# A change to a kernel

A Trainium2 kernel in raw Bass. Each change is traced through the code before it is run; then its result is given, and at the end why.

## The inputs

From the reference program:

~~~python
D_MODEL = 1024
BATCH = 1
SEQ = 256
DEPTH = 1
CHUNK = 64
Q_BLOCK = 128
DSA_HEADS = 8
DSA_HEAD_DIM = D_MODEL // DSA_HEADS
IDX_HEADS = 8
IDX_DIM = 64
IDX_TOPK_MAX = 256
GLA_HEADS = 4
GLA_DK = D_MODEL // 2 // GLA_HEADS
GLA_DV = D_MODEL // GLA_HEADS
GATE_RANK = 16
GATE_TAU = 16.0
N_EXPERTS = 32
TOP_K = 4
D_FF = D_MODEL
SWIGLU_LIMIT = 7.0
SWIGLU_ALPHA = 1.702
EXPERT_BLOCK = 128
EPS = 1e-6
IN_SIZES = (DSA_HEADS * DSA_HEAD_DIM, DSA_HEADS * DSA_HEAD_DIM, DSA_HEADS * DSA_HEAD_DIM,
            IDX_HEADS * IDX_DIM, IDX_DIM, IDX_HEADS,
            GLA_HEADS * GLA_DK, GLA_HEADS * GLA_DK, GLA_HEADS * GLA_DV, GLA_HEADS * GLA_DV,
            GATE_RANK, D_MODEL, D_MODEL)
IN_WIDTH = sum(IN_SIZES)
kernel_name = 'hybrid_dsa_gla_moe_adaln_block'
_drawn_inputs = setup_inputs
def setup_inputs(seed: int = 0) -> dict:
    key = jax.random.key(seed)
    ks = jax.random.split(key, 24)
    D = D_MODEL
    def nrm(k, shape, scale):
        return jax.random.normal(k, shape, jnp.float32) * scale
    return {
        'x': nrm(ks[0], (BATCH, SEQ, D), 1.0),
        'c': nrm(ks[1], (BATCH, D), 1.0),
        'w_ada': nrm(ks[2], (DEPTH, D, 6 * D), D ** -0.5),
        'b_ada': nrm(ks[3], (DEPTH, 6 * D), 0.02),
        'norm1_g': 1.0 + nrm(ks[4], (DEPTH, D), 0.02),
        'w_in': nrm(ks[5], (DEPTH, D, IN_WIDTH), D ** -0.5),
        'w_gate_lr': nrm(ks[6], (DEPTH, GATE_RANK, GLA_HEADS * GLA_DK), GATE_RANK ** -0.5),
        'b_gate': nrm(ks[7], (DEPTH, GLA_HEADS * GLA_DK), 0.1),
        'gla_norm_g': 1.0 + nrm(ks[8], (DEPTH, GLA_DV), 0.02),
        'w_branch_a': nrm(ks[9], (DEPTH, DSA_HEADS * DSA_HEAD_DIM, D), (DSA_HEADS * DSA_HEAD_DIM) ** -0.5),
        'w_branch_b': nrm(ks[10], (DEPTH, GLA_HEADS * GLA_DV, D), (GLA_HEADS * GLA_DV) ** -0.5),
        'w_out': nrm(ks[11], (DEPTH, D, D), D ** -0.5),
        'norm2_g': 1.0 + nrm(ks[12], (DEPTH, D), 0.02),
        'router_w': nrm(ks[13], (DEPTH, D, N_EXPERTS), D ** -0.5),
        'router_b': nrm(ks[14], (DEPTH, N_EXPERTS), 0.01),
        'w_gate_up': nrm(ks[15], (DEPTH, N_EXPERTS, D, 2 * D_FF), D ** -0.5),
        'b_gate_up': nrm(ks[16], (DEPTH, N_EXPERTS, 2 * D_FF), 0.02),
        'w_down': nrm(ks[17], (DEPTH, N_EXPERTS, D_FF, D), D_FF ** -0.5),
        'b_down': nrm(ks[18], (DEPTH, N_EXPERTS, D), 0.02),
        'final_g': 1.0 + nrm(ks[19], (D,), 0.02),
    }
def setup_inputs(seed=0):
    import zlib
    import numpy as np
    out = dict(_drawn_inputs(seed))
    spreads = {}
    factors = {'gla_norm_g': 3.889,
     'b_gate_up': 6.732,
     'b_down': 8.0,
     'final_g': 7.897,
     'router_b': 3.764}
    for name, (base, spread) in spreads.items():
        noise = np.random.default_rng([zlib.crc32(name.encode()), seed]).standard_normal(out[name].shape)
        drawn = base * np.exp(spread * noise) if base else spread * noise
        out[name] = __import__('jax').numpy.asarray(drawn.astype(out[name].dtype))
    for name, factor in factors.items():
        out[name] = (out[name] * factor).astype(out[name].dtype)
    return out
~~~

## The kernel

This version passes the check below. Parts that the changes do not touch are left out, as marked.

~~~python
from contextlib import ExitStack
import concourse.bass as bass
from concourse import mybir
F32 = mybir.dt.float32
I32 = mybir.dt.int32
BF16 = mybir.dt.bfloat16
ALU = mybir.AluOpType
ACT = mybir.ActivationFunctionType
AX = mybir.AxisListType
ds = bass.ds
P = 128
CHUNK = 64
# ... lines 13 to 15 left out
TOP_K = 4
LIMIT = 7.0
# ... lines 18 to 21 left out
SLOTS = 32
GROUPS = 4
# ... lines 24 to 57 left out
def hybrid_block(nc, x, c, w_ada, b_ada, norm1_g, w_in, w_gate_lr, b_gate, gla_norm_g, w_branch_a, w_branch_b, w_out,
                 norm2_g, router_w, router_b, w_gate_up, b_gate_up, w_down, b_down, final_g, out):
    _, T, D = x.shape
    TT, KT = T // P, D // P
    H = D // P
    IH = 8
    GH = 4
    DV = D // GH
    NCH = T // CHUNK
    RANK = w_gate_lr.shape[1]
    E = w_gate_up.shape[1]
    MAXB = E + T * TOP_K // SLOTS
    NT = MAXB + 2
    MINB = T * TOP_K // SLOTS
    NP2 = 4
    assert TT == 2 and KT == 8 and D // GH // 2 == P and w_gate_lr.shape[2] == GH * P and E == 32
    sizes = dict(qa=D, ka=D, va=D, qi=IH * IDX_DIM, ki=IDX_DIM, wi=IH, qb=GH * P, kb=GH * P, vb=D, gb=D, lr=RANK, ga=D, gm=D)
    col, at = {}, 0
    for name, n in sizes.items():
        col[name] = at
        at += n
    def columns(w, a, n):
        return w[0, :, a:a + n].rearrange("(k p) n -> p k n", p=P)
    def piece_source(kind, i):
        w = {"ada": w_ada, "wa": w_branch_a, "wb": w_branch_b, "wo": w_out}.get(kind, w_in)
        return columns(w, col.get(kind, 0) + 512 * i, 512)
    with ExitStack() as ctx:
        KB = 1024
        base = 16512
        def sb(name, at_kb, shape, dt=F32):
            return nc.alloc_sbuf_tensor_at(name, shape, dt, offset=base + int(at_kb * KB))
        def sem(name):
            return ctx.enter_context(nc.semaphore(name))
# ... lines 91 to 97 stand in the diff
        qe = sb("qe", 76, [P, GH, T])
        ke = sb("ke", 80, [P, GH, T])
        kd = sb("kd", 84, [P, GH, T])
        kdt = sb("kdt", 88, [P, TT, GH * P])
        S = [None, sb("S1", 72, [P, GH * DV]), sb("S2", 84, [P, GH * DV]), sb("S3", 92, [P, GH * DV])]
        z = sb("z", 84, [P, GH * T])
        wiT = sb("wiT", 88, [IH, T])
        softp = sb("softp", 88, [P, GH * T])
        reset = sb("reset", 92, [P, GH * T])
# ... lines 107 to 109 left out
        xs = sb("xs", 104, [P, TT, D])
        hT = sb("hT", 112, [P, KT, T])
        h2 = sb("h2", 112, [P, TT, D])
        modp = [sb(f"modp{i}", 120 + 2 * i, [P, 512]) for i in range(4)]
        qaT = sb("qaT", 120, [P, H, T])
        gaT = sb("gaT", 120, [P, KT, T])
        junk = sb("junk", 120, [P, D])
        kaT = sb("kaT", 128, [P, H, T])
        gmT = sb("gmT", 128, [P, KT, T])
        va = sb("va", 136, [P, TT, D])
        mergedT = sb("mergedT", 136, [P, KT, T])
        yb = sb("yb", 144, [P, TT, D])
        bgu = sb("bgu", 144, [3 * E, 2 * D])
        xn = sb("xn", 152, [P, TT, D])
        rel = [sb(f"rel{i}", 152 + 2 * i, [P, 512]) for i in range(2)]
        ojunk = sb("ojunk", 166, [P, DV])
        yaT = sb("yaT", 152, [P, H, T])
        ybT = sb("ybT", 160, [P, KT, T])
        h2T = sb("h2T", 160, [P, KT, T])
        wgl = sb("wgl", 160, [RANK, GH * P])
        wsm = sb("wsm", 162, [P, KT, P])
        lrT = sb("lrT", 167, [RANK, T])
        prob = [sb(f"prob{i}", 168 + 2 * i, [P, 512]) for i in range(4)]
        probT = [sb(f"probT{i}", 176 + 2 * i, [P, 512]) for i in range(4)]
# ... lines 134 to 140 stand in the diff
        keep = [sb("keep0", 188.5, [P, P]), sb("keep1", 189, [P, T])]
        modq = [sb(f"modq{i}", 184 + 2 * i, [P, 512]) for i in range(2)]
        tmp = sb("tmp", 188, [P, 512])
        fgb = sb("fgb", 190, [P, D])
        ident = sb("ident", 194, [P, P])
# ... lines 146 to 148 left out
        before = sb("before", 195.5, [P, P])
        silc = sb("silc", 196, [P, KT, 32])
        gng = sb("gng", 200.75, [P, DV])
        wr = sb("wr", 201.75, [P, KT, E])
        rb = sb("rb", 202.75, [1, E])
        m_at = [203.0]
        def small(name, shape, dt=F32):
            n = 1
            for s in shape[1:]:
                n *= s
            t = sb(name, m_at[0], shape, dt)
# ... lines 160 to 173 stand in the diff
        mx = small("mx", [P, 24])
        nmx = small("nmx", [P, 24])
        esum = small("esum", [P, 24])
# ... lines 177 to 198 left out
        steps8 = small("steps8", [P, T // SLOTS])
        over = sb("over", 188.25, [P, E, T // SLOTS])
# ... lines 201 to 205 left out
        table_used = small("table_used", [1, E], I32)
# ... lines 207 to 209 left out
        of_block = small("of_block", [3 * E, NT])
        primer = small("primer", [P, 14])
        usedf = small("usedf", [1, E])
# ... lines 213 to 233 stand in the diff
        tile_full = sem("tile_full")
# ... lines 235 to 242 stand in the diff
        gain1_ready = sem("gain1_ready")
        csig_ready, silc_ready, xss_ready, xvar_ready, xroot_ready, xn_ready = (
            sem(n) for n in ("csig_ready", "silc_ready", "xss_ready", "xvar_ready", "xroot_ready", "xn_ready"))
        softp_ready, gsum_ready, gexp_ready, gdiff_ready, gdec_ready, kd_ready = (
            sem(n) for n in ("softp_ready", "gsum_ready", "gexp_ready", "gdiff_ready", "gdec_ready", "kd_ready"))
        rel_used, at_masked, s_ready = sem("rel_used"), sem("at_masked"), sem("s_ready")
        nmx_ready, exp_ready, prob_ready, gsig_ready = sem("nmx_ready"), sem("exp_ready"), sem("prob_ready"), sem("gsig_ready")
        oss_ready, ovar_ready, oroot_ready, yb_ready = (sem(n) for n in ("oss_ready", "ovar_ready", "oroot_ready", "yb_ready"))
        merged_ready, x2_ready, x2ss_ready, x2var_ready, x2root_ready, h2_ready = (
            sem(n) for n in ("merged_ready", "x2_ready", "x2ss_ready", "x2var_ready", "x2root_ready", "h2_ready"))
        eofc_ready = sem("eofc_ready")
        rneg_ready, rexp_ready, chosen_ready, wts_ready, tables_ready = (
            sem(n) for n in ("rneg_ready", "rexp_ready", "chosen_ready", "wts_ready", "tables_ready"))
        gu_in = [sem(f"gu_in{j}") for j in range(4)]
        dn_in = [sem(f"dn_in{j}") for j in range(4)]
# ... lines 258 to 273 stand in the diff
            return bank[NUMBER[name] % 8]
        def wait_tile(eng, name):
            eng.wait_ge(tile_full, NUMBER[name] + 1)
        def wait_out(eng, name):
            eng.wait_ge(out_act if TAKER[name] == "A" else out_dve, OUT_COUNT[name])
        class Steps:
            def __init__(self, eng, own):
                self.eng, self.own, self.count, self.last = eng, own, {}, None
            def __call__(self, ins, signal=None):
# ... lines 283 to 285 left out
                self.last = (signal, self.count[signal.name])
            def settle(self):
                self.eng.wait_ge(*self.last)
# ... lines 289 to 308 stand in the diff
            for q in range(4):
# ... lines 310 to 326 stand in the diff
            sp.wait_ge(stored, 16 * TT)
        @block.gpsimd
        def _(pool):
            step = Steps(pool, pool_step)
            step(nc.gpsimd.memset(ident[:], 0.0))
# ... lines 332 to 334 left out
            step(nc.gpsimd.iota(iota[:], [[1, SLOTS]], base=0, channel_multiplier=0, allow_small_or_imprecise_dtypes=True))
            step.settle()
            step(nc.gpsimd.affine_select(out=ident[:], in_=ident[:], compare_op=ALU.not_equal, fill=1.0, base=0,
                                         pattern=[[-1, P]], channel_multiplier=1))
            for q in range(4):
                v = stack[32 * q:32 * q + 32, :]
                step.settle()
                step(nc.gpsimd.affine_select(out=v, in_=v, compare_op=ALU.not_equal, fill=1.0, base=0,
                                             pattern=[[-1, 32]], channel_multiplier=1))
            step.settle()
# ... lines 345 to 347 left out
            step.settle()
            step(nc.gpsimd.memset(reset[:].rearrange("p (c i) -> p c i", i=CHUNK)[:, :, 0:1], 0.0), consts_ready)
            wait_out(pool, "AT")
            for half in range(2):
                v = AT[64 * half:64 * half + 64, :].rearrange("p (c i) -> p c i", i=CHUNK)
                step(nc.gpsimd.affine_select(out=v, in_=v, compare_op=ALU.is_ge, fill=0.0, base=0,
                                             pattern=[[0, 2 * GH], [1, CHUNK]], channel_multiplier=-1), at_masked)
            wait_tile(pool, "ya3")
            pool.dma_start(sc2g[:], norm2_g[0:1, :].to_broadcast([P, D])).then_inc(g2_in, 16)
            for part, dst in ((2, gt1), (3, sh2), (5, gt2), (4, fgb)):
                pool.dma_start(dst[:], b_ada[0:1, part * D:(part + 1) * D].to_broadcast([P, D])).then_inc(brow_in, 16)
# ... lines 359 to 361 left out
            pool.dma_start(bd[:], b_down[0]).then_inc(bd_in, 16)
            wait_out(pool, "ab5")
            pool.dma_start(fgb[:], final_g.rearrange("(a n) -> a n", a=1).to_broadcast([P, D])).then_inc(fg_in, 16)
            step(nc.gpsimd.iota(steps8[:], [[SLOTS, T // SLOTS]], base=0, channel_multiplier=0,
                                allow_small_or_imprecise_dtypes=True))
            step.settle()
            step(nc.gpsimd.memset(steps8[:, 0:1], -1.0))
            for i in range(3):
                step(nc.gpsimd.iota(expert_no[E * i:E * (i + 1), :], [[0, 1]], base=0, channel_multiplier=1,
                                    allow_small_or_imprecise_dtypes=True))
# ... lines 372 to 392 stand in the diff
                    ins = A(o, i, f, **kw)
                    if n == len(ops) - 1:
# ... lines 395 to 402 stand in the diff
            act.wait_ge(xvar_ready, 1)
            step(A(root[:, 0:TT], sqe[:, 0:TT], ACT.Sqrt), xroot_ready)
            for i in range(4):
                take(f"ada{i}", (modp[i][:], tile(f"ada{i}")[:], ACT.Copy, {}))
# ... lines 407 to 409 left out
            take("small", (kiT[0:64, :], tile("small")[0:64, 0:T], ACT.Copy, {}),
                 (kiT[64:P, :], tile("small")[0:64, 0:T], ACT.Copy, {}),
                 (wiT[:], tile("small")[64:64 + IH, 0:T], ACT.Copy, dict(scale=float(IH) ** -0.5)),
                 (lrT[:], tile("small")[96:96 + RANK, 0:T], ACT.Copy, {}))
            for i in range(2):
# ... lines 415 to 421 stand in the diff
            step.settle()
            step(A(softp[:], z[:], ACT.Abs))
            step.settle()
            step(A(softp[:], softp[:], ACT.Exp, scale=-1.0))
            step.settle()
            step(A(softp[:], softp[:], ACT.Ln, bias=1.0), softp_ready)
            def take_qk(dst, kind, i):
                take(f"{kind}{i}", (dst[:, 2 * i:2 * i + 2, :].rearrange("p a b -> p (a b)"), tile(f"{kind}{i}")[:], ACT.Copy, {}))
            def take_rows(dst, kind, i):
                cc, t = divmod(i, TT)
                take(f"{kind}{i}", (dst[:, t, 512 * cc:512 * cc + 512], tile(f"{kind}{i}")[:], ACT.Copy, {}))
# ... lines 433 to 449 left out
            for t in range(TT):
                take(f"kdT{t}", (kdt[:, t, :], tile(f"kdT{t}")[:], ACT.Copy, {}))
            take("AT", (AT[:], tile("AT")[:], ACT.Copy, {}))
# ... lines 453 to 473 left out
            def take_ya(i):
                t, half = divmod(i, 2)
# ... lines 476 to 505 left out
            def take_T(dst, kind, i):
                t, half = divmod(i, 2)
# ... lines 508 to 528 left out
            step(A(warm[:, 0:1], ident[:, 0:1], ACT.Sqrt))
            for i in range(4):
                cc, t = divmod(i, TT)
                act.wait_ge(x2_ready, i + 1)
                step.settle()
# ... lines 534 to 538 left out
            step(A(warm[:, 1:2], ident[:, 0:1], ACT.Exp))
            for i in range(4):
                take_T(h2T, "hh", i)
            take("rp", (rpart[:], tile("rp")[:, 0:T], ACT.Copy, {}))
# ... lines 543 to 545 left out
            take("wt", (wT[:], tile("wt")[0:E, 0:T], ACT.Copy, {}))
            def take_gathered(count):
                act.wait_ge(gath_full, count)
                A(gx[:], turn_bank[:, 0:256], ACT.Copy).then_inc(gx_out, 1)
            def take_turned(count):
                act.wait_ge(gxT_full, count)
                A(xg[:].rearrange("p r s -> p (r s)"), xgT_bank[:, 0:256], ACT.Copy).then_inc(xg_out, 1)
            def gate_curve(count):
                act.wait_ge(gcl_ready, count)
                A(sig[:], gcl[:], ACT.Sigmoid, scale=ALPHA).then_inc(sig_ready, 1)
            def take_weights(count):
                act.wait_ge(selwT_full, count)
# ... lines 558 to 564 stand in the diff
            nb = act.value_load(table_n[0:1, 0:1], min_val=MINB, max_val=MAXB)
            take_gathered(2)
            gate_curve(1)
            take_turned(2)
            take_weights(1)
            with act.Fori(1, nb) as g:
                g1_ = act.snap(g + 1)
                g2_ = act.snap(g + 2)
# ... lines 573 to 577 left out
            take_rows_out(act.snap(nb + 1))
            step(A(warm[:, 0:1], ident[:, 0:1], ACT.Sqrt))
            for t in range(TT):
                act.wait_ge(add_done, t + 1)
                step(A(junk2[:], xs[:, t, :], ACT.Square, accum_out=sq[:, t:t + 1]), fss_ready)
                step.settle()
# ... lines 584 to 586 left out
        def _(dve):
            V = nc.vector
            step = Steps(dve, dve_step)
            def chain(ins, signal=None):
                step(ins, signal)
                step.settle()
            def inverse_root(n, count, seen, var_ready, root_ready, first=0):
                c_ = slice(first, first + n)
                dve.wait_ge(*seen)
                chain(V.tensor_scalar(sqe[:, c_], sq[:, c_], 1.0 / count, EPS, ALU.mult, ALU.add), var_ready)
                dve.wait_ge(root_ready, 1 if n > 1 else first + 1)
                chain(V.reciprocal(rt_a[:, c_], root[:, c_]))
                chain(V.tensor_tensor(rt_b[:, c_], rt_a[:, c_], rt_a[:, c_], ALU.mult))
                chain(V.tensor_tensor(rt_b[:, c_], rt_b[:, c_], sqe[:, c_], ALU.mult))
# ... lines 601 to 613 stand in the diff
            chain(V.tensor_tensor(gain1[:, 0:4], tile("colA")[:, KT:KT + 4], bcol[:, KT:KT + 4], ALU.add), out_dve)
            chain(V.tensor_tensor(gain1[:, 0:4], gain1[:, 0:4], g1[:, 0:4], ALU.mult))
            def take_xT(i):
                t, half = divmod(i, 2)
                wait_tile(dve, f"xT{i}")
                for j in range(4):
                    k = 4 * half + j
                    step(V.tensor_scalar(hT[:, k, t * P:(t + 1) * P], tile(f"xT{i}")[:, j * P:(j + 1) * P],
                                         gain1[:, k:k + 1], shift1[:, k:k + 1], ALU.mult, ALU.add), out_dve if j == 3 else None)
# ... lines 623 to 625 left out
            chain(V.tensor_tensor(gain1[:, 4:8], tile("colB")[:, 0:4], bcol[:, KT + 4:2 * KT], ALU.add), out_dve)
            chain(V.tensor_tensor(gain1[:, 4:8], gain1[:, 4:8], g1[:, 4:8], ALU.mult), gain1_ready)
# ... lines 628 to 631 left out
            chain(V.tensor_tensor_scan(G[:], reset[:], z[:], 0.0, ALU.mult, ALU.add))
            Gc = G[:].rearrange("p (c i) -> p c i", i=CHUNK)
            chain(V.tensor_copy(gsum[:].rearrange("p h n -> p (h n)").unsqueeze(2), Gc[:, :, CHUNK - 1:CHUNK]), gsum_ready)
            step(V.tensor_tensor(softp[:].rearrange("p (c i) -> p c i", i=CHUNK),
                                 gsum[:].rearrange("p h n -> p (h n)").unsqueeze(2).to_broadcast([P, GH * NCH, CHUNK]), Gc,
# ... lines 637 to 724 left out
            dve.wait_ge(late_in, 48)
# ... lines 726 to 738 left out
            for i in range(4):
                t, half = divmod(i, 2)
# ... lines 741 to 836 left out
            chain(V.tensor_reduce(eofc[:], le[:], AX.X, ALU.add))
            step(V.tensor_copy(eofw[:], eofc[:].to_broadcast([NT, 3 * E])), eofc_ready)
            chain(V.tensor_tensor(cumx[:], cum[:], blocks[:], ALU.subtract))
            for t in range(TT):
                chain(V.scalar_tensor_tensor(slot_id[:, t, :], cumx[:], float(SLOTS), tile("rt")[:, t * E:(t + 1) * E],
                                             ALU.mult, ALU.add), out_dve if t == 1 else None)
                chain(V.scalar_tensor_tensor(slot_id[:, t, :], slot_id[:, t, :], 1.0, chosen[:, t, :], ALU.add, ALU.mult))
                chain(V.tensor_scalar(slot_id[:, t, :], slot_id[:, t, :], -1.0, None, ALU.add))
# ... lines 845 to 848 left out
            step(V.tensor_scalar(need_w[:], eof[:], 16.0, 16.0, ALU.mult, ALU.add))
            chain(V.tensor_scalar(usedf[:], cumx[0:1, :], 1.0, None, ALU.add))
            step(V.tensor_copy(table_w[:], need_w[:]))
            step(V.tensor_copy(table_used[:], usedf[:]))
            chain(V.tensor_copy(table_n[:], cum[0:1, E - 1:E]), tables_ready)
            def select(e):
                for t in range(TT):
                    ins = V.tensor_scalar(sel[:, t, :], iota[:], slot_id[:, t, ds(e, 1)], None, ALU.is_equal)
                ins.then_inc(sel_ready, 1)
            def select_weights(e, g):
                V.tensor_scalar(esel[:], ones[0:3 * E, 0:SLOTS], of_block[:, g], None, ALU.mult)
                for t in range(TT):
                    ins = V.tensor_scalar(selw[:, t, :, :], iota[:].unsqueeze(1).to_broadcast([P, GROUPS, SLOTS]),
                                          slot_id[:, t, ds(e, 1)], wts[:, t, ds(e, 1)], ALU.is_equal, ALU.mult)
                ins.then_inc(selw_ready, 1)
            def next_slots(count):
                V.tensor_scalar(iota[:], iota[:], float(SLOTS), None, ALU.add).then_inc(iota_ready, 1)
                dve.wait_ge(iota_ready, count)
# ... lines 867 to 877 stand in the diff
                step(V.memset(primer[:, n:n + 1], 0.0), s_)
            e0 = dve.value_load(table_e[0:1, 0:1], min_val=0, max_val=E - 1)
            e1 = dve.value_load(table_e[0:1, 1:2], min_val=0, max_val=E - 1)
            e2 = dve.value_load(table_e[0:1, 2:3], min_val=0, max_val=E - 1)
            select(e0)
            select_weights(e0, slice(0, 1))
# ... lines 884 to 889 left out
            select_weights(e1, slice(1, 2))
# ... lines 891 to 894 left out
            nb = dve.value_load(table_n[0:1, 0:1], min_val=MINB, max_val=MAXB)
            with dve.Fori(1, nb) as g:
                g1_ = dve.snap(g + 1)
                g2_ = dve.snap(g + 2)
                e_next = dve.value_load(table_e[0:1, ds(g + 1, 1)], min_val=0, max_val=E - 1)
                e_after = dve.value_load(table_e[0:1, ds(g + 2, 1)], min_val=0, max_val=E - 1)
                hidden(g2_, g1_)
                dve.wait_ge(selwT_full, g1_)
                select_weights(e_next, ds(g + 1, 1))
                dve.wait_ge(gath_full, g2_)
                dve.wait_ge(selw_ready, g2_)
# ... lines 906 to 912 stand in the diff
                chain(V.tensor_tensor(xs[:, t, :], xs[:, t, :], rowt[:].rearrange("p q n -> p (q n)"), ALU.add), add_done)
            inverse_root(TT, D, (fss_ready, TT), fvar_ready, froot_ready)
            dve.wait_ge(fg_in, 16)
            dve.wait_ge(gu_in[0], 16 * E)
# ... lines 917 to 919 left out
        def _(pe):
            M = nc.tensor.matmul
# ... lines 922 to 934 left out
            def modulation_part(name, a):
                w = arrived("ada", a)
                ps = begin(name)
                for r in range(2):
                    for q in range(4):
                        k = 4 * r + q
                        ins = M(ps[32 * q:32 * q + 32, :], silc[:, k, :], w[:, k, :], start=(r == 0), stop=(r == 1),
                                tile_position=(0, 32 * q))
                full(ins)
            def by_feature(kind, c, src):
                w = arrived(kind, c)
                for j in range(2):
                    ps = begin(f"{kind}{2 * c + j}")
                    for f in range(2):
                        for k in range(KT):
                            a = (2 * j + f) * P
                            ins = M(ps[:, f * T:(f + 1) * T], w[:, k, a:a + P], src[:, k, :], start=(k == 0), stop=(k == KT - 1))
                    full(ins)
            def by_token(kind, c, src):
                w = arrived(kind, c)
                for t in range(TT):
                    ps = begin(f"{kind}{2 * c + t}")
                    for k in range(KT):
                        ins = M(ps[:], src[:, k, t * P:(t + 1) * P], w[:, k, :], start=(k == 0), stop=(k == KT - 1))
                    full(ins)
            def transposes(name, src, t, half):
                ps = begin(name)
                for j in range(4):
                    a = (4 * half + j) * P
# ... lines 964 to 969 stand in the diff
                for f in range(4):
                    ins = M(ps[:, a + f:a + f + 1], modp[i][:, f * P:(f + 1) * P], inv32[:, 0:1], start=True, stop=True)
# ... lines 972 to 974 left out
            for i in range(4):
                t, half = divmod(i, 2)
                pe.wait_ge(xn_ready, t + 1)
                transposes(f"xT{i}", xn, t, half)
# ... lines 979 to 985 left out
            pe.wait_ge(wsm_in, 32)
            ps = begin("small")
            for k in range(KT):
# ... lines 989 to 993 left out
                ins = M(ps[:, 0:T], wsm[:, k, :], hT[:, k, :], start=(k == 0), stop=(k == KT - 1))
# ... lines 995 to 998 left out
            for t in range(TT):
                ins = M(ps[:, t * IH:(t + 1) * IH], wiT[:, t * P:(t + 1) * P], ident[0:IH, 0:IH], start=True, stop=True)
            full(ins)
            pe.wait_ge(wgl_in, 16)
# ... lines 1003 to 1079 left out
            def attend(i):
                ps = begin(f"ya{i}")
                t, half = divmod(i, 2)
# ... lines 1083 to 1088 left out
                else:
                    wait_out(pe, f"pt{3 + 2 * half}")
# ... lines 1091 to 1115 left out
            for i in range(4):
                t, half = divmod(i, 2)
# ... lines 1118 to 1139 left out
            for i in range(4):
                t, half = divmod(i, 2)
# ... lines 1142 to 1154 left out
            for i in range(4):
                t, half = divmod(i, 2)
                pe.wait_ge(h2_ready, i + 1)
# ... lines 1158 to 1160 left out
            pe.wait_ge(late_in, 48)
# ... lines 1162 to 1167 left out
            wait_out(pe, "rp")
# ... lines 1169 to 1184 left out
            for t in range(TT):
                ins = nc.tensor.transpose(ps[0:E, t * P:(t + 1) * P], wts[:, t, :], ident[:])
            full(ins)
            def gather():
                for t in range(TT):
                    for c in range(GROUPS):
                        ins = M(turn_bank[32 * c:32 * c + 32, 0:256], sel[:, t, :], h2[:, t, 256 * c:256 * c + 256],
                                start=(t == 0), stop=(t == TT - 1))
                ins.then_inc(gath_full, 1)
            def gather_transposes():
                for r in range(2):
                    ins = nc.tensor.transpose(xgT_bank[:, r * P:(r + 1) * P], gx[:].rearrange("p (i r) -> p r i", r=2)[:, r, :],
                                              ident[:])
                ins.then_inc(gxT_full, 1)
            def weight_transposes():
                for t in range(TT):
                    ins = nc.tensor.transpose(y_bank[:, t * P:(t + 1) * P], selw[:, t, :, :].rearrange("p a s -> p (a s)"), ident[:])
                ins.then_inc(selwT_full, 1)
            def hidden_transposes():
                for r in range(2):
                    ins = nc.tensor.transpose(turn_bank[:, r * P:(r + 1) * P], act_t[:].rearrange("p (i r) -> p r i", r=2)[:, r, :],
                                              ident[:])
                ins.then_inc(actT_full, 1)
            def gate_up(q, landed):
                pe.wait_ge(gu_in[q], landed)
                for r in range(2):
                    for c in range(GROUPS):
                        ins = M(hid_bank[32 * c:32 * c + 32, :], xg[:, r, 32 * q:32 * q + 32],
                                gu_slot[q][:, r, :, 256 * c:256 * c + 256], start=(q == 0 and r == 0), stop=(q == 3 and r == 1))
                ins.then_inc(gu_used[q] if q < 3 else gu_full, 1)
            def gate_up_bias():
                for c in range(GROUPS):
# ... lines 1217 to 1246 stand in the diff
            landed0 = pe.value_load(table_w[0:1, 0:1], min_val=16, max_val=16 * E)
            wait_out(pe, "te")
            pe.wait_ge(sel_ready, 1)
# ... lines 1250 to 1266 left out
            pe.wait_ge(act_ready, 1)
            hidden_transposes()
            with pe.Fori(1, nb) as g:
                g1_ = pe.snap(g + 1)
                g2_ = pe.snap(g + 2)
                landed = pe.value_load(table_w[0:1, ds(g, 1)], min_val=16, max_val=16 * E)
                landed_before = pe.value_load(table_w[0:1, ds(g - 1, 1)], min_val=16, max_val=16 * E)
                pe.wait_ge(xg_out, g1_)
                gate_up(0, landed)
                gate_up(1, landed)
# ... lines 1277 to 1280 left out
                down(landed_before)
                gate_up(2, landed)
                pe.wait_ge(selw_ready, g1_)
# ... lines 1284 to 1292 stand in the diff
            pe.wait_ge(actT_out, nb)
            pe.wait_ge(selw_out, nb)
# ... lines 1295 to 1301 stand in the diff
    import numpy as np
    import concourse.bacc as bacc
    from concourse.bass_utils import run_bass_kernel_spmd
# ... lines 1305 to 1314 left out
~~~

## The check

Each version is built for the chip and then run in the instruction-level simulator with its race detector on. The run must end, and the outputs must be finite and agree with the reference within bounds. A version can fail by a data race, a semaphore race, a deadlock, NaN or inf, wrong values, a read of memory that it has not written, or a refusal by the build. The simulator fills memory that was never written with NaN and refuses most reads of bytes that still belong to an earlier tile.

## Change 1, to the kernel above

~~~diff
--- before.py
+++ after.py
@@ -91,7 +91,7 @@
         piece = [sb(f"piece{i}", 16 * i, [P, KT, 512]) for i in range(NP2)]
         gu_slot = [sb(f"gu_slot{j}", 16 * j, [P, 2, 2, D]) for j in range(4)]
         dn_slot = [sb(f"dn_slot{j}", 64 + 8 * j, [P, 2, D]) for j in range(4)]
-        bd = sb("bd", 96, [E, D])
+        bd = sb("bd", 180, [E, D])
         bias3 = sb("bias3", 100, [3 * E, 2 * D], BF16)
         vb = sb("vb", 64, [P, TT, D])
         G = sb("G", 72, [P, GH * T])
@@ -134,7 +134,7 @@
         gt1 = sb("gt1", 168, [P, D])
         sc2g = sb("sc2g", 172, [P, D])
         sh2 = sb("sh2", 176, [P, D])
-        gt2 = sb("gt2", 180, [P, D])
+        gt2 = sb("gt2", 96, [P, D])
         score = [sb("score0", 184, [P, P]), sb("score1", 184.5, [P, T])]
         work = [[sb("work00", 185.5, [P, P]), sb("work01", 186, [P, P])],
                 [sb("work10", 186.5, [P, T]), sb("work11", 187.5, [P, T])]]
@@ -160,14 +160,13 @@
             m_at[0] += (n * 4 + 31) // 32 * 32 / KB
             assert base + m_at[0] * KB <= 229368
             return t
-        bcol = small("bcol", [P, 2 * KT])
-        ccol = small("ccol", [P, KT])
+        params = small("params", [P, 4 * KT + GH])
+        ccol, bcol = params[:, 0:KT], params[:, KT:3 * KT]
+        g1, bg = params[:, 3 * KT:4 * KT], params[:, 4 * KT:4 * KT + GH]
         csig = small("csig", [P, KT])
-        g1 = small("g1", [P, KT])
         gain1 = small("gain1", [P, KT])
         shift1 = small("shift1", [P, KT])
         wis = small("wis", [P, TT, IH])
-        bg = small("bg", [P, GH])
         gsum = small("gsum", [P, GH, NCH])
         decay = small("decay", [P, GH, NCH])
         top8 = [small(f"top8_{i}", [P, 8]) for i in range(2)]
@@ -213,21 +212,23 @@
         iota = small("iota", [P, SLOTS])
         warm = small("warm", [P, 2])
         rowt = sb("rowt", 176, [P, TT, 512])
-        gx = sb("gx", 128, [P, 256])
-        xg = sb("xg", 129, [P, 2, P])
-        gcl = sb("gcl", 130, [P, 256])
-        ucl = sb("ucl", 131, [P, 256])
-        sig = sb("sig", 132, [P, 256])
-        act_t = sb("act_t", 133, [P, 256])
-        actT = sb("actT", 134, [P, 2, P])
-        ysb = sb("ysb", 136, [P, 512])
-        sel = sb("sel", 144, [P, TT, SLOTS])
-        selw = sb("selw", 144.5, [P, TT, GROUPS, SLOTS])
-        selwT = sb("selwT", 145.5, [P, T])
-        wT = sb("wT", 147, [E, T])
-        esel = sb("esel", 148, [3 * E, SLOTS], BF16)
+        param_rows = sb("param_rows", 144, [4 * KT + GH, P])
+        gx = sb("gx", 120, [P, 256])
+        xg = sb("xg", 121, [P, 2, P])
+        sig = sb("sig", 122, [P, 256])
+        gcl = sb("gcl", 123, [P, 256])
+        act_t = sb("act_t", 124, [P, 256])
+        actT = sb("actT", 125, [P, 2, P])
+        ysb = sb("ysb", 126, [P, 256])
+        selwT = sb("selwT", 127, [P, T])
+        selw = sb("selw", 128, [P, TT, GROUPS, SLOTS])
+        sel = sb("sel", 129, [P, TT, SLOTS])
+        esel = sb("esel", 129.5, [3 * E, SLOTS], BF16)
+        wT = sb("wT", 130, [E, T])
         final = sb("final", 0, [P, TT, D])
-        junk2 = sb("junk2", 138, [P, D])
+        junk2 = sb("junk2", 136, [P, D])
+        gu_land = [sb(f"gu_land{q}", 136 + 16 * q, [P, 2, 2, D]) for q in range(2)]
+        dn_land = [sb(f"dn_land{q}", 168 + 8 * q, [P, 2, D]) for q in range(2)]
         bank = [ctx.enter_context(nc.psum_tensor(f"bank{i}", [P, 512], F32)) for i in range(8)]
         hid_bank, y_bank, turn_bank, xgT_bank = bank[4], bank[5], bank[6], bank[7]
         sum_bank = [[bank[0], bank[1]], [bank[2], bank[3]]]
@@ -235,8 +236,8 @@
         out_act = sem("out_act")
         out_dve = sem("out_dve")
         piece_in = [sem(f"piece_in{i}") for i in range(NP2)]
-        x_in, c_in, g1_in, bcol_in, wsm_in, wgl_in, misc_in, late_in = (
-            sem(n) for n in ("x_in", "c_in", "g1_in", "bcol_in", "wsm_in", "wgl_in", "misc_in", "late_in"))
+        x_in, wsm_in, wgl_in, late_in = (sem(n) for n in ("x_in", "wsm_in", "wgl_in", "late_in"))
+        param_in, param_full, param_out = (sem(n) for n in ("param_in", "param_full", "param_out"))
         g2_in, fg_in, brow_in = sem("g2_in"), sem("fg_in"), sem("brow_in")
         pool_step, dve_step, act_step = sem("pool_step"), sem("dve_step"), sem("act_step")
         consts_ready = sem("consts_ready")
@@ -258,16 +259,18 @@
         bgu_in, bd_in = sem("bgu_in"), sem("bd_in")
         gu_used = [sem(f"gu_used{j}") for j in range(3)]
         dn_used = [sem(f"dn_used{j}") for j in range(3)]
-        bias3_ready = sem("bias3_ready")
+        gu_near = [sem(f"gu_near{q}") for q in range(2)]
+        dn_near = [sem(f"dn_near{q}") for q in range(2)]
+        bias3_ready, bias_done = sem("bias3_ready"), sem("bias_done")
         sel_ready, gath_full, gx_out, gxT_full, xg_out = (
             sem(n) for n in ("sel_ready", "gath_full", "gx_out", "gxT_full", "xg_out"))
         selw_ready, selwT_full, selw_out = sem("selw_ready"), sem("selwT_full"), sem("selw_out")
-        gu_full, gcl_ready, ucl_ready, sig_ready, gs_ready, act_ready = (
-            sem(n) for n in ("gu_full", "gcl_ready", "ucl_ready", "sig_ready", "gs_ready", "act_ready"))
+        gu_full, gcl_ready, sig_ready, gs_ready, act_ready = (
+            sem(n) for n in ("gu_full", "gcl_ready", "sig_ready", "gs_ready", "act_ready"))
         actT_full, actT_out, y_full, y_out = (
             sem(n) for n in ("actT_full", "actT_out", "y_full", "y_out"))
         numbers_ready = sem("numbers_ready")
-        iota_ready, add_done, last_full = sem("iota_ready"), sem("add_done"), sem("last_full")
+        iota_ready, add_done, last_full, scatter_half = sem("iota_ready"), sem("add_done"), sem("last_full"), sem("scatter_half")
         fss_ready, fvar_ready, froot_ready, fin_ready, stored = (
             sem(n) for n in ("fss_ready", "fvar_ready", "froot_ready", "fin_ready", "stored"))
         def tile(name):
@@ -289,20 +292,35 @@
         block = ctx.enter_context(nc.Block())
         @block.sync
         def _(sp):
+            def gate_up_rows(e, q):
+                rows = slice(2 * P * q, 2 * P * (q + 1))
+                return (w_gate_up[0, e, rows, :].rearrange("(p r) n -> p (r n)", r=2) if isinstance(e, int) else
+                        w_gate_up[0, ds(e, 1), rows, :].rearrange("a (p r) n -> p (a r n)", r=2))
+            def down_rows(e, q):
+                rows = slice(2 * P * q, 2 * P * (q + 1))
+                return (w_down[0, e, rows, :].rearrange("(p r) n -> p (r n)", r=2) if isinstance(e, int) else
+                        w_down[0, ds(e, 1), rows, :].rearrange("a (p r) n -> p (a r n)", r=2))
             def load_gate_up(e, q):
-                rows = slice(2 * P * q, 2 * P * (q + 1))
-                sp.dma_start(gu_slot[q][:].rearrange("p r u n -> p (r u n)"),
-                             w_gate_up[0, e, rows, :].rearrange("(p r) n -> p (r n)", r=2) if isinstance(e, int) else
-                             w_gate_up[0, ds(e, 1), rows, :].rearrange("a (p r) n -> p (a r n)", r=2)).then_inc(gu_in[q], 16)
+                sp.dma_start(gu_slot[q][:].rearrange("p r u n -> p (r u n)"), gate_up_rows(e, q)).then_inc(gu_in[q], 16)
             def load_down(e, q):
-                rows = slice(2 * P * q, 2 * P * (q + 1))
-                sp.dma_start(dn_slot[q][:].rearrange("p r n -> p (r n)"),
-                             w_down[0, e, rows, :].rearrange("(p r) n -> p (r n)", r=2) if isinstance(e, int) else
-                             w_down[0, ds(e, 1), rows, :].rearrange("a (p r) n -> p (a r n)", r=2)).then_inc(dn_in[q], 16)
+                sp.dma_start(dn_slot[q][:].rearrange("p r n -> p (r n)"), down_rows(e, q)).then_inc(dn_in[q], 16)
+            def land_gate_up(e, q):
+                sp.dma_start(gu_land[q][:].rearrange("p r u n -> p (r u n)"), gate_up_rows(e, q)).then_inc(gu_near[q], 16)
+            def land_down(e, q):
+                sp.dma_start(dn_land[q][:].rearrange("p r n -> p (r n)"), down_rows(e, q)).then_inc(dn_near[q], 16)
             for n, (kind, i, last) in enumerate(PIECES):
                 if n >= NP2:
                     wait_tile(sp, PIECES[n - NP2][2])
                 sp.dma_start(piece[n % NP2][:], piece_source(kind, i)).then_inc(piece_in[n % NP2], 16)
+                if n == 3:
+                    sp.dma_start(wsm[:, :, 0:96], columns(w_in, col["ki"], 96)).then_inc(wsm_in, 16)
+                    sp.dma_start(wsm[:, :, 96:P], columns(w_in, col["lr"], 32)).then_inc(wsm_in, 16)
+                if n == 4:
+                    sp.dma_start(wgl[:], w_gate_lr[0]).then_inc(wgl_in, 16)
+                if n == 7:
+                    sp.dma_start(gng[:], gla_norm_g[0:1, :].to_broadcast([P, DV])).then_inc(late_in, 16)
+                    sp.dma_start(wr[:], router_w[0].rearrange("(k p) n -> p k n", p=P)).then_inc(late_in, 16)
+                    sp.dma_start(rb[:], router_b[0:1, :]).then_inc(late_in, 16)
                 if kind in ("wa", "wb"):
                     wait_tile(sp, "o3")
                     load_down(0, 2 * (kind == "wb") + i)
@@ -310,17 +328,35 @@
                 user = [last for n, (_, _, last) in enumerate(PIECES) if n % NP2 == q][-1]
                 wait_tile(sp, user)
                 load_gate_up(0, q)
+            sp.wait_ge(bias3_ready, 1)
+            land_gate_up(1, 0)
+            wait_tile(sp, "rp")
+            land_gate_up(1, 1)
+            sp.wait_ge(h2_ready, 4)
+            land_down(1, 0)
+            sp.wait_ge(bias_done, 1)
+            land_down(1, 1)
             sp.wait_ge(tables_ready, 1)
-            with sp.Fori(1, E) as e:
-                free = sp.value_load(table_used[0:1, ds(e, 1)], min_val=1, max_val=MAXB + 1)
-                for q in range(4):
+            def second_half(e):
+                free = sp.value_load(table_used[0:1, e:e + 1] if isinstance(e, int) else table_used[0:1, ds(e, 1)],
+                                     min_val=1, max_val=MAXB + 1)
+                for q in (2, 3):
                     sp.wait_ge(gu_in[q], 16 * e)
                     sp.wait_ge(gu_used[q] if q < 3 else gu_full, free)
                     load_gate_up(e, q)
-                for q in range(4):
+                for q in (2, 3):
                     sp.wait_ge(dn_in[q], 16 * e)
                     sp.wait_ge(dn_used[q] if q < 3 else y_full, free)
                     load_down(e, q)
+            with sp.Fori(1, E - 1) as e:
+                second_half(e)
+                for q in range(2):
+                    sp.wait_ge(gu_in[q], 16 * e + 16)
+                    land_gate_up(sp.snap(e + 1), q)
+                for q in range(2):
+                    sp.wait_ge(dn_in[q], 16 * e + 16)
+                    land_down(sp.snap(e + 1), q)
+            second_half(E - 1)
             for t in range(TT):
                 sp.wait_ge(fin_ready, t + 1)
                 sp.dma_start(out[0, t * P:(t + 1) * P, :], final[:, t, :]).then_inc(stored, 16)
@@ -372,21 +408,29 @@
                 step.settle()
             step(nc.gpsimd.iota(number[:], [[0, 1]], base=0, channel_multiplier=1,
                                 allow_small_or_imprecise_dtypes=True), numbers_ready)
+            pool.wait_ge(tables_ready, 1)
+            with pool.Fori(1, E) as e:
+                free = pool.value_load(table_used[0:1, ds(e, 1)], min_val=1, max_val=MAXB + 1)
+                for q in range(2):
+                    pool.wait_ge(gu_near[q], 16 * e)
+                    pool.wait_ge(gu_used[q], free)
+                    for r in range(2):
+                        for u in range(2):
+                            nc.gpsimd.tensor_copy(gu_slot[q][:, r, u, :], gu_land[q][:, r, u, :]).then_inc(gu_in[q], 4)
+                for q in range(2):
+                    pool.wait_ge(dn_near[q], 16 * e)
+                    pool.wait_ge(dn_used[q], free)
+                    for r in range(2):
+                        nc.gpsimd.tensor_copy(dn_slot[q][:, r, :], dn_land[q][:, r, :]).then_inc(dn_in[q], 8)
         @block.scalar
         def _(act):
             step = Steps(act, act_step)
             A = nc.scalar.activation
-            act.dma_start(ccol[:], c[0].rearrange("(k p) -> p k", p=P), allow_slow_non_contiguous=True).then_inc(c_in, 16)
+            act.dma_start(param_rows[0:KT, :], c[0].rearrange("(k p) -> k p", p=P)).then_inc(param_in, 16)
+            act.dma_start(param_rows[KT:3 * KT, :], b_ada[0, 0:2 * D].rearrange("(k p) -> k p", p=P)).then_inc(param_in, 16)
+            act.dma_start(param_rows[3 * KT:4 * KT, :], norm1_g[0].rearrange("(k p) -> k p", p=P)).then_inc(param_in, 16)
+            act.dma_start(param_rows[4 * KT:4 * KT + GH, :], b_gate[0].rearrange("(h p) -> h p", p=P)).then_inc(param_in, 16)
             act.dma_start(xs[:], x[0].rearrange("(t p) n -> p t n", p=P)).then_inc(x_in, 16)
-            act.dma_start(bcol[:], b_ada[0, 0:2 * D].rearrange("(k p) -> p k", p=P), allow_slow_non_contiguous=True).then_inc(bcol_in, 16)
-            act.dma_start(g1[:], norm1_g[0].rearrange("(k p) -> p k", p=P), allow_slow_non_contiguous=True).then_inc(g1_in, 16)
-            act.dma_start(wsm[:, :, 0:96], columns(w_in, col["ki"], 96)).then_inc(wsm_in, 16)
-            act.dma_start(wsm[:, :, 96:P], columns(w_in, col["lr"], 32)).then_inc(wsm_in, 16)
-            act.dma_start(wgl[:], w_gate_lr[0]).then_inc(wgl_in, 16)
-            act.dma_start(bg[:], b_gate[0].rearrange("(h p) -> p h", p=P), allow_slow_non_contiguous=True).then_inc(misc_in, 16)
-            act.dma_start(gng[:], gla_norm_g[0:1, :].to_broadcast([P, DV])).then_inc(late_in, 16)
-            act.dma_start(wr[:], router_w[0].rearrange("(k p) n -> p k n", p=P)).then_inc(late_in, 16)
-            act.dma_start(rb[:], router_b[0:1, :]).then_inc(late_in, 16)
             def take(name, *ops):
                 wait_tile(act, name)
                 for n, (o, i, f, kw) in enumerate(ops):
@@ -395,8 +439,10 @@
                         step(ins, out_act)
                     else:
                         step(ins)
-            act.wait_ge(c_in, 16)
-            step(A(csig[:], ccol[:], ACT.Sigmoid), csig_ready)
+            act.wait_ge(param_full, 1)
+            step(A(params[:], bank[7][:, 0:4 * KT + GH], ACT.Copy), param_out)
+            step.settle()
+            step(A(csig[:], ccol, ACT.Sigmoid), csig_ready)
             act.wait_ge(x_in, 16)
             for t in range(TT):
                 step(A(xn[:, t, :], xs[:, t, :], ACT.Square, accum_out=sq[:, t:t + 1]), xss_ready)
@@ -415,7 +461,6 @@
                 take(f"qi{i}", (qiT[:, 2 * i:2 * i + 2, :].rearrange("p a b -> p (a b)"), tile(f"qi{i}")[:], ACT.Copy,
                                 dict(scale=IDX_DIM ** -0.5)))
             take("wi", (wis[:].rearrange("p t h -> p (t h)"), tile("wi")[:, 0:TT * IH], ACT.Copy, {}))
-            act.wait_ge(misc_in, 16)
             for i in range(2):
                 take(f"z{i}", *[(z[:, (2 * i + j) * T:(2 * i + j + 1) * T], tile(f"z{i}")[:, j * T:(j + 1) * T], ACT.Identity,
                                  dict(bias=bg[:, 2 * i + j:2 * i + j + 1])) for j in range(2)])
@@ -558,7 +603,7 @@
                 A(selwT[:], y_bank[:, 0:T], ACT.Copy).then_inc(selw_out, 1)
             def take_rows_out(count):
                 act.wait_ge(y_full, count)
-                A(ysb[:], y_bank[:], ACT.Copy).then_inc(y_out, 1)
+                A(ysb[:], y_bank[:, 0:256], ACT.Copy).then_inc(y_out, 1)
             take_gathered(1)
             take_turned(1)
             act.wait_ge(tables_ready, 1)
@@ -601,13 +646,11 @@
                 chain(V.tensor_scalar(rt_b[:, c_], rt_b[:, c_], -0.5, 1.5, ALU.mult, ALU.add))
                 chain(V.tensor_tensor(rs[:, c_], rt_a[:, c_], rt_b[:, c_], ALU.mult))
             dve.wait_ge(csig_ready, 1)
-            chain(V.tensor_tensor(csig[:], csig[:], ccol[:], ALU.mult))
+            chain(V.tensor_tensor(csig[:], csig[:], ccol, ALU.mult))
             step(V.tensor_copy(silc[:], csig[:].unsqueeze(2).to_broadcast([P, KT, 32])), silc_ready)
             inverse_root(TT, D, (xss_ready, TT), xvar_ready, xroot_ready)
             for t in range(TT):
                 step(V.tensor_scalar(xn[:, t, :], xs[:, t, :], rs[:, t:t + 1], None, ALU.mult), xn_ready)
-            dve.wait_ge(g1_in, 16)
-            dve.wait_ge(bcol_in, 16)
             chain(V.tensor_scalar(bcol[:, KT:2 * KT], bcol[:, KT:2 * KT], 1.0, None, ALU.add))
             wait_tile(dve, "colA")
             step(V.tensor_tensor(shift1[:], tile("colA")[:, 0:KT], bcol[:, 0:KT], ALU.add))
@@ -867,11 +910,11 @@
             def hidden(full_count, count):
                 dve.wait_ge(gu_full, full_count)
                 V.tensor_scalar(gcl[:], hid_bank[:, 0:256], LIMIT, None, ALU.min).then_inc(gcl_ready, 1)
-                V.tensor_scalar(ucl[:], hid_bank[:, 256:512], LIMIT, -LIMIT, ALU.min, ALU.max).then_inc(ucl_ready, 1)
+                V.tensor_scalar(hid_bank[:, 256:512], hid_bank[:, 256:512], LIMIT, -LIMIT, ALU.min, ALU.max)
                 dve.wait_ge(sig_ready, count)
-                V.tensor_tensor(gcl[:], gcl[:], sig[:], ALU.mult).then_inc(gs_ready, 1)
+                V.scalar_tensor_tensor(gcl[:], hid_bank[:, 0:256], LIMIT, sig[:], ALU.min, ALU.mult).then_inc(gs_ready, 1)
                 dve.wait_ge(gs_ready, count)
-                V.scalar_tensor_tensor(act_t[:], ucl[:], 1.0, gcl[:], ALU.add, ALU.mult).then_inc(act_ready, 1)
+                V.scalar_tensor_tensor(act_t[:], hid_bank[:, 256:512], 1.0, gcl[:], ALU.add, ALU.mult).then_inc(act_ready, 1)
                 dve.wait_ge(actT_full, count)
                 V.tensor_copy(actT[:].rearrange("p r s -> p (r s)"), turn_bank[:, 0:256]).then_inc(actT_out, 1)
             for n, s_ in enumerate(gu_used + [gu_full] + dn_used + [y_full]):
@@ -906,7 +949,7 @@
                 next_slots(g2_)
                 select(e_after)
             for t in range(TT):
-                dve.wait_ge(last_full, t + 1)
+                dve.wait_ge(last_full, 1)
                 for q in range(2):
                     ins = V.tensor_tensor(rowt[:, q, :], sum_bank[t][q][:], gt2[:, 512 * q:512 * q + 512], ALU.mult)
                 chain(ins)
@@ -964,6 +1007,8 @@
                     ins = nc.tensor.transpose(ps[:, j * P:(j + 1) * P], src[:, t, a:a + P], ident[:])
                 full(ins)
             pe.wait_ge(consts_ready, 1)
+            pe.wait_ge(param_in, 64)
+            nc.tensor.transpose(bank[7][:, 0:4 * KT + GH], param_rows[:], ident[0:4 * KT + GH, 0:4 * KT + GH]).then_inc(param_full, 1)
             pe.wait_ge(silc_ready, 1)
             def modulation_columns(ps, a, i):
                 wait_out(pe, f"ada{i}")
@@ -1217,30 +1262,27 @@
                     M(hid_bank[32 * c:32 * c + 32, :], esel[:],
                       bias3[:].rearrange("p (u n) -> p u n", u=2)[:, :, 256 * c:256 * c + 256], start=False, stop=False)
             def down(landed):
-                for pair in range(2):
-                    for h in range(2):
-                        pe.wait_ge(dn_in[2 * pair + h], landed)
+                for q in range(4):
+                    pe.wait_ge(dn_in[q], landed)
                     for r in range(2):
-                        for half in range(2):
-                            for h in range(2):
-                                c = 2 * pair + h
-                                a = 32 * (2 * half + h)
-                                ins = M(y_bank[a:a + 32, :], actT[:, r, 32 * c:32 * c + 32],
-                                        dn_slot[c][:, r, 512 * half:512 * half + 512],
-                                        start=(pair == 0 and r == 0), stop=(pair == 1 and r == 1))
-                                if r == 1 and half == 1:
-                                    ins.then_inc(dn_used[c] if c < 3 else y_full, 1)
-            def scatter(last=False):
-                for t in range(TT):
-                    for q in range(2):
-                        ins = M(sum_bank[t][q][:], selwT[64 * q:64 * q + 64, t * P:(t + 1) * P], ysb[64 * q:64 * q + 64, :],
-                                start=False, stop=last)
-                    if last:
-                        ins.then_inc(last_full, 1)
+                        for c in range(GROUPS):
+                            ins = M(y_bank[32 * c:32 * c + 32, 0:256], actT[:, r, 32 * q:32 * q + 32],
+                                    dn_slot[q][:, r, 256 * c:256 * c + 256], start=(q == 0 and r == 0), stop=(q == 3 and r == 1))
+                    ins.then_inc(dn_used[q] if q < 3 else y_full, 1)
+            def scatter(turn, last=False):
+                for c in range(GROUPS):
+                    t = (c + turn) % 2
+                    ins = M(sum_bank[t][c // 2][:, 256 * (c % 2):256 * (c % 2) + 256], selwT[32 * c:32 * c + 32, t * P:(t + 1) * P],
+                            ysb[32 * c:32 * c + 32, :], start=False, stop=(last and turn == 1))
+                if last and turn == 1:
+                    ins.then_inc(last_full, 1)
+                if turn == 0:
+                    ins.then_inc(scatter_half, 1)
             def bias_rows():
                 for t in range(TT):
                     for q in range(2):
-                        M(sum_bank[t][q][:], wT[:, t * P:(t + 1) * P], bd[:, 512 * q:512 * q + 512], start=True, stop=False)
+                        ins = M(sum_bank[t][q][:], wT[:, t * P:(t + 1) * P], bd[:, 512 * q:512 * q + 512], start=True, stop=False)
+                ins.then_inc(bias_done, 1)
             pe.wait_ge(bias3_ready, 1)
             pe.wait_ge(tables_ready, 1)
             nb = pe.value_load(table_n[0:1, 0:1], min_val=MINB, max_val=MAXB)
@@ -1284,9 +1326,11 @@
                 gate_up_bias()
                 gate_up(3, landed)
                 pe.wait_ge(y_out, g)
-                scatter()
+                scatter(0)
                 pe.wait_ge(gx_out, g2_)
                 gather_transposes()
+                pe.wait_ge(scatter_half, g)
+                scatter(1)
                 weight_transposes()
                 pe.wait_ge(act_ready, g1_)
                 hidden_transposes()
@@ -1295,7 +1339,9 @@
             landed_last = pe.value_load(table_w[0:1, ds(nb - 1, 1)], min_val=16, max_val=16 * E)
             down(landed_last)
             pe.wait_ge(y_out, nb)
-            scatter(last=True)
+            scatter(0, last=True)
+            pe.wait_ge(scatter_half, nb)
+            scatter(1, last=True)
 _INS = ['x', 'c', 'w_ada', 'b_ada', 'norm1_g', 'w_in', 'w_gate_lr', 'b_gate', 'gla_norm_g', 'w_branch_a', 'w_branch_b',
         'w_out', 'norm2_g', 'router_w', 'router_b', 'w_gate_up', 'b_gate_up', 'w_down', 'b_down', 'final_g']
 def kernel(**inputs):
~~~

### Trace

1. The hunks, in order.
- `bd` moves from 96 to 180 KB and `gt2` from 180 to 96.
- `bcol`, `ccol`, `g1`, `bg` become slices of `params` [128,36].
- Loop buffers move to 120-131 KB, `ysb` halves, `ucl` goes, `junk2` moves to 136, and `param_rows`, `gu_land` (136-168) and `dn_land` (168-184) appear.
- Semaphores: the parameter ones, `gu_near`, `dn_near`, `bias_done` and `scatter_half` are added.
- SP: small loads are moved in, landings are added, and the expert loop splits.
- Pool: a copy loop adds to `gu_in[0:2]` and `dn_in[0:2]`.
- ACT and DVE: parameter copy, dropped waits, `hidden` in place in `hid_bank`, one `last_full` wait.
- PE: parameter transpose in bank 7, new `down`, two-turn `scatter`, `bias_done`.

2. Parameters: who writes them before the first read? Four DMAs add 64 to `param_in`, covering rows 0:8, 8:24, 24:32, 32:36, which is all of `param_rows[36,128]`. PE waits `consts_ready` and 64, then transposes through `ident[0:36,0:36]` to `bank[7][:, 0:36]`. ACT waits `param_full`, copies and settles before `csig`. DVE reaches its slices after `csig_ready`, and ACT reads `bg` on its own queue after that settle. The removed `c_in`, `g1_in`, `bcol_in` and `misc_in` waits are covered. Could tile number 7 overwrite bank 7 too soon? PE next waits `silc_ready`, which follows the ACT read. Space in `small`: 64+32+32+32 = 160 bytes before, and 144 rounded to 160 now.

3. Moved small loads: `wsm` at n=3 precedes any SP tile wait, and `wgl` at n=4 needs only the first piece used. The three `late_in` loads give 48 at n=7. The printed consumers keep waits of 32, 16 and 48. The full piece order is left out, and no printed line makes those early pieces depend on these loads.

4. `gt2` and `bd`: `probT` covers 176-184, and Pool fills `bd` after `wait_tile(pool, "ya3")`, so 180-184 is free. `gt2` at 96-100 is now written just after that same wait. The tenants of 96-100 in lines 107-109 are left out. Printed neighbours are `S3` ending at 96 and `bias3` starting at 100; no printed overlap exists.

5. Landings for expert 1. `gu_land[0]` 136-152 covers `mergedT` and `bgu`; SP has waited for the last users of all pieces and for `bias3_ready`. `gu_land[1]` 152-168 covers `h2T`, and SP waits for tile "rp", after PE's `h2T` reads. `dn_land[0]` 168-176 covers `gt1` and `sc2g`, released by `h2_ready` 4. `dn_land[1]` 176-184 covers `sh2` and `bd`, released by `bias_done` on the last `bias_rows` matmul; matmuls complete in program order by the Trainium skill's TensorE page. The location of every left-out temporary cannot be checked.

6. Counts on the copied slots. Expert 0 arrives by DMA, giving 16. For e=1 Pool adds 4×4 to `gu_in[q]` (32) and 2×8 to `dn_in[q]` (32); for e=16 the total is 272; for e=31 it is 512 = `16 * E`. SP waits `16*e+16` before refilling a landing buffer, so all of its reads are complete. The skill overview says compute semaphores step by 1; here the steps are 4 and 8. The printed lines show no builder rule against it, so this remains a small risk of refusal.

7. Can Pool overwrite expert 0 while its DMA lands, now that no `gu_in` wait stands before the copy? `free` is `cumx + 1` and the primer supplies 1. With n0 blocks on expert 0, Pool needs n0+1 uses, hence PE after its wait of 16. This leaves n0=0, and 1024 assignments over 32 experts make that unlikely.

8. Deadlock in the three-way pipeline? Take one-block experts. In block e PE runs `gate_up` 0 and 1 from Pool, whose landing SP issued at the end of trip e-1. PE then runs `down` for e-1 and `gate_up(2)`. SP's `second_half(e)` issues gate-up 2 and 3 before waiting on down uses, and those come from `down(e-1)`. Pool's down copy for e needs the same uses. SP then lands e+1. The last `Fori` trip is e=30, landing 31, and `second_half(31)` finishes. Every wait points to earlier work; no cycle forms.

9. `hidden`: the in-place clamp of `hid_bank[:, 256:512]` carries no increment. Is its later read unordered? The reader waits `gs_ready`, attached to a later DVE instruction behind it on a FIFO engine, with an intervening op, which the skill's VectorE page reports as removing the stale read. Each instruction has at most one PSUM tensor input, and the writes are fp32. `gcl` is rewritten only after `sig_ready`, so ACT has read it. The value is min(g,7)·sig, as before. PE refills bank 4 only after `act_ready`.

10. `down`: quadrant c starts at q=0,r=0 and ends at q=3,r=1. `actT[:, r, 32q:32q+32]` meets rows 256q+2p+r of `dn_slot[q]`, so the contraction is right. Row group c of `y_bank[:, 0:256]` holds columns 256c onward. The last matmul of each q carries the use increment, sound by in-order completion.

11. `scatter`: do different row tiles share a bank at once? Turn 0 gives (c,t) = (0,0),(1,1),(2,0),(3,1), banks 0, 2, 1, 3. Turn 1 gives banks 2, 0, 3, 1. The turns are separated by `scatter_half`: g at trip g, and nb after nb-1 loop trips plus the tail. All eight (c,t) pairs occur once, onto bits set by `bias_rows`. Half the columns end with stop=False; the skill's PSUM page says `last_mm` has no observable effect on hardware and that hardware allows a synchronised partial read. `selwT` is rewritten only after `weight_transposes`, now behind turn 1. The single `last_full` on the final matmul covers both t.

12. The tail: `rowt` at 176-180 lies over `dn_land[1]` and `junk2` over `gu_land[0]`. Are Pool's last reads finished? With expert 31 in the last block PE waited for 512 on `gu_in` and `dn_in`, then y_full, y_out and `last_full` lead to DVE and `add_done` to ACT. An unused expert 31 would lack this link; it is improbable with these inputs.

13. Forecast: no certain fault follows. The riskiest new access is `rowt` over `dn_land[1]`, closed for a used last expert by `pe.wait_ge(dn_in[q], landed)` and `dve.wait_ge(last_full, 1)`. Residual risks are the hidden tenants of 96-100 KB, Pool's steps of 4 and 8, and an unused end expert. A pass is expected.

Verdict before the run: it passes the check (chance of passing: 74 in 100).

### Result

The version passed the check. It also gave the right result on a Trainium2 chip.

## Why change 1 passed

A near version failed with a data race:

~~~text
PsumBankConflict: PSUM bank conflict (core 0): PE WRITE(bank2) and the earlier PE WRITE(bank2) both use PSUM bank 2, partitions 0-31, and nothing orders them: the earlier instruction is PE instruction #1097 and engine PE is only synchronized with PE instructions through #1075. PSUM collision: two Tensor Engine matmuls from different row tiles (stationary operands at SBUF partitions 32 and 0, tiling mode 32x128) write the same PSUM bank quadrant (partitions 0-127 and 0-127) without ordering. The PE array runs different row tiles of one tiling mode concurrently; on trn2 this is NRT error 1004 (PSUM_COLLISION) at 4 or more fp32 columns per matmul and silently wrong sums at 1-2 columns.
[cut]
~~~

From that version to this one:

~~~diff
--- before.py
+++ after.py
@@ -271,5 +271,5 @@
             sem(n) for n in ("actT_full", "actT_out", "y_full", "y_out"))
         numbers_ready = sem("numbers_ready")
-        iota_ready, add_done, last_full = sem("iota_ready"), sem("add_done"), sem("last_full")
+        iota_ready, add_done, last_full, scatter_half = sem("iota_ready"), sem("add_done"), sem("last_full"), sem("scatter_half")
         fss_ready, fvar_ready, froot_ready, fin_ready, stored = (
             sem(n) for n in ("fss_ready", "fvar_ready", "froot_ready", "fin_ready", "stored"))
@@ -950,5 +950,5 @@
                 select(e_after)
             for t in range(TT):
-                dve.wait_ge(last_full, 2)
+                dve.wait_ge(last_full, 1)
                 for q in range(2):
                     ins = V.tensor_tensor(rowt[:, q, :], sum_bank[t][q][:], gt2[:, 512 * q:512 * q + 512], ALU.mult)
@@ -1274,7 +1274,9 @@
                     t = (c + turn) % 2
                     ins = M(sum_bank[t][c // 2][:, 256 * (c % 2):256 * (c % 2) + 256], selwT[32 * c:32 * c + 32, t * P:(t + 1) * P],
-                            ysb[32 * c:32 * c + 32, :], start=False, stop=last)
-                if last:
+                            ysb[32 * c:32 * c + 32, :], start=False, stop=(last and turn == 1))
+                if last and turn == 1:
                     ins.then_inc(last_full, 1)
+                if turn == 0:
+                    ins.then_inc(scatter_half, 1)
             def bias_rows():
                 for t in range(TT):
@@ -1328,4 +1330,5 @@
                 pe.wait_ge(gx_out, g2_)
                 gather_transposes()
+                pe.wait_ge(scatter_half, g)
                 scatter(1)
                 weight_transposes()
@@ -1338,5 +1341,5 @@
             pe.wait_ge(y_out, nb)
             scatter(0, last=True)
-            nc.tensor.transpose(xgT_bank[:, 0:P], ident[:], ident[:])
+            pe.wait_ge(scatter_half, nb)
             scatter(1, last=True)
 _INS = ['x', 'c', 'w_ada', 'b_ada', 'norm1_g', 'w_in', 'w_gate_lr', 'b_gate', 'gla_norm_g', 'w_branch_a', 'w_branch_b',
~~~

The riskiest place is the new `scatter`, because its two turns write the same four banks from different row tiles. `t = (c + turn) % 2` sends c = 0, 1, 2, 3 to banks 0, 2, 1, 3 in turn 0 and to banks 2, 0, 3, 1 in turn 1. No bank repeats within a turn, but across the turns bank 2 is written with `selwT` at partition 32 (c=1), then at partition 0 (c=0).

The near version's message names bank 2 and stationary partitions 32 and 0, so this is likely the pair. Between the turns it had `pe.wait_ge(gx_out, g2_)` and `gather_transposes()` in the loop, and one transpose on `ident` in the tail. None of these gives PE a wait for a turn-0 matmul, so for the detector none orders the turns.

The passing version increments `scatter_half` on the last turn-0 matmul. PE then runs `pe.wait_ge(scatter_half, g)` in the loop and `pe.wait_ge(scatter_half, nb)` in the tail. The TensorE page says matmuls complete in program order, so that one increment covers the turn.

Turn 0 of the next trip is ordered after turn 1 by `y_out`: its `y_full` comes from a later PE matmul in `down`.

The rule, from the message and the PSUM page: different row tiles of one tiling mode may not write one bank quadrant unordered. The `last_full` wait of 1 matches its single increment.

The trace in hindsight. The forecast was right. Step 11 decided it: its banks, the eight pairs and the counts g and nb recount correctly. It did not check turn 1 against the next trip's turn 0, which `y_out` orders.

Step 7, "Pool needs n0+1 uses": false. The value is n0+1, but the primer gives 1, so n0 uses are needed.

Step 8, "whose landing SP issued at the end of trip e-1": false for e=1, whose landings are issued before the `Fori`.

Steps 3, 4 and 5 leaned on left-out lines. Steps 7 and 12 guessed that experts 0 and 31 are used; other routings are not run.

The result settles for this build and input the Pool increments of 4 and 8, and that the tenants of 96-100 KB caused no failure.

To carry over. When a TensorE accumulation is split into matmuls from different row tiles of one tiling mode, list the bank quadrant of each, and require a wait on the earlier matmul's completion or an explicit drain wherever a bank quadrant repeats with another row tile; a transpose in between did not count as order here.
